# New row layout for the split activations, a contiguous wide product in the second layer, a fix-up for leading tokens, and re-budgeted SBUF pools

A Trainium2 kernel in Tile, reviewed for correctness before it was run.

## The reference

~~~python
import jax, jax.numpy as jnp
from jax import lax
import numpy as np
D_MODEL = 2048
BATCH = 1
SEQ = 256
DEPTH = 2
N_META = 16
RET_HEADS = 8
RET_DK = D_MODEL // 16
RET_DV = 2 * RET_DK
RET_QK_W = RET_HEADS * RET_DK
RET_V_W = RET_HEADS * RET_DV
CONV_W = D_MODEL
CONV_K = 3
CHUNK = 128
ROPE_BASE = 10000.0
EPS = 1e-6
N_BRANCH = 2
IN_SIZES = (RET_QK_W, RET_QK_W, RET_V_W, RET_V_W, CONV_W, CONV_W, CONV_W, CONV_W, D_MODEL, D_MODEL)
IN_COLS = RET_QK_W * 2 + RET_V_W * 2 + CONV_W * 4 + D_MODEL * 2
kernel_name = "hybrid_retention_shortconv_gated_merge"
def rms_norm(x, g):
    xf = x.astype(jnp.float32)
    y = xf * lax.rsqrt(jnp.mean(xf * xf, axis=-1, keepdims=True) + EPS)
    return (y * g.astype(jnp.float32)).astype(x.dtype)
def split_columns(proj):
    points = []
    acc = 0
    for s in IN_SIZES[:-1]:
        acc += s
        points.append(acc)
    return jnp.split(proj, points, axis=-1)
def rotary(x, pos):
    half = x.shape[-1] // 2
    inv_freq = ROPE_BASE ** (-jnp.arange(half, dtype=jnp.float32) / half)
    ang = pos.astype(jnp.float32)[:, None] * inv_freq[None, :]
    cos = jnp.cos(ang)[None, :, None, :]
    sin = jnp.sin(ang)[None, :, None, :]
    xf = x.astype(jnp.float32)
    x1, x2 = xf[..., :half], xf[..., half:]
    out = jnp.concatenate([x1 * cos - x2 * sin, x1 * sin + x2 * cos], axis=-1)
    return out.astype(x.dtype)
def retention_chunkwise(q, k, v):
    B, L, H, dk = q.shape
    dv = v.shape[-1]
    pad = (-L) % CHUNK
    padw = ((0, 0), (pad, 0), (0, 0), (0, 0))
    q, k, v = [jnp.pad(t.astype(jnp.float32), padw) for t in (q, k, v)]
    n = (L + pad) // CHUNK
    def to_chunks(t):
        return t.reshape(B, n, CHUNK, H, t.shape[-1]).transpose(1, 0, 3, 2, 4)
    qc, kc, vc = to_chunks(q), to_chunks(k), to_chunks(v)
    log_g = jnp.log(1.0 - jnp.exp2(-5.0 - jnp.arange(H, dtype=jnp.float32)))
    idx = jnp.arange(CHUNK, dtype=jnp.float32)
    diff = idx[:, None] - idx[None, :]
    decay = jnp.where(diff >= 0, jnp.exp(log_g[:, None, None] * jnp.maximum(diff, 0.0)), 0.0)
    q_decay = jnp.exp(log_g[:, None] * (idx + 1.0))[None, :, :, None]
    k_decay = jnp.exp(log_g[:, None] * (CHUNK - 1.0 - idx))[None, :, :, None]
    chunk_decay = jnp.exp(log_g * CHUNK)[None, :, None, None]
    def step(state, xs):
        qi, ki, vi = xs
        scores = jnp.einsum('bhid,bhjd->bhij', qi, ki) * decay[None]
        inner = jnp.einsum('bhij,bhjv->bhiv', scores, vi)
        cross = jnp.einsum('bhid,bhdv->bhiv', qi, state) * q_decay
        new_state = state * chunk_decay + jnp.einsum('bhjd,bhjv->bhdv', ki * k_decay, vi)
        return new_state, inner + cross
    s0 = jnp.zeros((B, H, dk, dv), jnp.float32)
    _, out = lax.scan(step, s0, (qc, kc, vc))
    out = out.transpose(1, 0, 3, 2, 4).reshape(B, n * CHUNK, H, dv)
    return out[:, pad:]
def head_group_norm(y, g):
    B, L, H, dv = y.shape
    mu = jnp.mean(y, axis=-1, keepdims=True)
    yc = y - mu
    var = jnp.mean(yc * yc, axis=-1, keepdims=True)
    yn = (yc * lax.rsqrt(var + EPS)).reshape(B, L, H * dv)
    return yn * g.astype(jnp.float32)
def causal_depthwise_conv(u, w, b):
    C = u.shape[-1]
    y = lax.conv_general_dilated(
        u, w[:, None, :].astype(u.dtype), window_strides=(1,), padding=[(CONV_K - 1, 0)],
        dimension_numbers=('NWC', 'WIO', 'NWC'), feature_group_count=C)
    return y + b.astype(u.dtype)
def hybrid_layer(h, pos, norm_g, w_in, conv_w, conv_b, gn_g, w_branch, w_out):
    B, L, _ = h.shape
    u = rms_norm(h, norm_g)
    proj = jnp.einsum('bld,de->ble', u, w_in)
    q, k, v, g_ret, c_x, c_pre, c_post, g_conv, m_ret, m_conv = split_columns(proj)
    q = rotary(q.reshape(B, L, RET_HEADS, RET_DK), pos) * (RET_DK ** -0.5)
    k = rotary(k.reshape(B, L, RET_HEADS, RET_DK), pos)
    v = v.reshape(B, L, RET_HEADS, RET_DV)
    y_ret = head_group_norm(retention_chunkwise(q, k, v), gn_g)
    y_ret = (y_ret * jax.nn.silu(g_ret.astype(jnp.float32))).astype(h.dtype)
    y_ret = jnp.einsum('blc,cd->bld', y_ret, w_branch[0])
    z = causal_depthwise_conv(c_pre * c_x, conv_w, conv_b)
    y_conv = (c_post * z) * jax.nn.silu(g_conv)
    y_conv = jnp.einsum('blc,cd->bld', y_conv, w_branch[1])
    merged = jax.nn.sigmoid(m_ret) * y_ret + jax.nn.sigmoid(m_conv) * y_conv
    return h + jnp.einsum('bld,de->ble', merged, w_out)
def setup_inputs(seed: int = 0) -> dict:
    key = jax.random.key(seed)
    ks = jax.random.split(key, 10)
    f32 = jnp.float32
    x = jax.random.normal(ks[0], (BATCH, SEQ, D_MODEL), f32)
    meta_tokens = jax.random.normal(ks[1], (N_META, D_MODEL), f32)
    norm_g = 1.0 + 0.02 * jax.random.normal(ks[2], (DEPTH, D_MODEL), f32)
    w_in = jax.random.normal(ks[3], (DEPTH, D_MODEL, IN_COLS), f32) * (D_MODEL ** -0.5)
    conv_w = jax.random.normal(ks[4], (DEPTH, CONV_K, CONV_W), f32) * (CONV_K ** -0.5)
    conv_b = 0.02 * jax.random.normal(ks[5], (DEPTH, CONV_W), f32)
    gn_g = 1.0 + 0.02 * jax.random.normal(ks[6], (DEPTH, RET_V_W), f32)
    w_branch = jax.random.normal(ks[7], (DEPTH, N_BRANCH, RET_V_W, D_MODEL), f32) * (RET_V_W ** -0.5)
    w_out = jax.random.normal(ks[8], (DEPTH, D_MODEL, D_MODEL), f32) * (D_MODEL ** -0.5)
    final_norm_g = 1.0 + 0.02 * jax.random.normal(ks[9], (D_MODEL,), f32)
    return {"x": x, "meta_tokens": meta_tokens, "norm_g": norm_g, "w_in": w_in,
            "conv_w": conv_w, "conv_b": conv_b, "gn_g": gn_g, "w_branch": w_branch,
            "w_out": w_out, "final_norm_g": final_norm_g}
def reference(x, meta_tokens, norm_g, w_in, conv_w, conv_b, gn_g, w_branch, w_out, final_norm_g):
    B = x.shape[0]
    meta = jnp.broadcast_to(meta_tokens.astype(x.dtype)[None], (B, N_META, x.shape[-1]))
    h = jnp.concatenate([meta, x], axis=1)
    pos = jnp.arange(h.shape[1], dtype=jnp.int32)
    for layer in range(DEPTH):
        h = hybrid_layer(h, pos, norm_g[layer], w_in[layer], conv_w[layer], conv_b[layer],
                         gn_g[layer], w_branch[layer], w_out[layer])
    return rms_norm(h, final_norm_g)[:, N_META:]
_drawn_inputs = setup_inputs
def setup_inputs(seed=0):
    import zlib
    import numpy as np
    out = dict(_drawn_inputs(seed))
    spreads = {}
    factors = {'conv_b': 6.171, 'gn_g': 6.209, 'final_norm_g': 2.787}
    for name, (base, spread) in spreads.items():
        noise = np.random.default_rng([zlib.crc32(name.encode()), seed]).standard_normal(out[name].shape)
        drawn = base * np.exp(spread * noise) if base else spread * noise
        out[name] = __import__('jax').numpy.asarray(drawn.astype(out[name].dtype))
    for name, factor in factors.items():
        out[name] = (out[name] * factor).astype(out[name].dtype)
    return out
~~~

## The kernel before

This version passed the check below.

~~~python
from contextlib import ExitStack
import numpy as np
import concourse.bass as bass
import concourse.tile as tile
from concourse import mybir
from concourse._compat import with_exitstack
F32 = mybir.dt.float32
F32R = mybir.dt.float32r
AF = mybir.ActivationFunctionType
ALU = mybir.AluOpType
PSUM = bass.MemoryType.PSUM
D = 2048
SEQ = 256
META = 16
L = SEQ + META
DEPTH = 2
P = 128
KC = D // P
HEADS = 8
DK = 128
DV = 256
EPS = 1e-6
HALF = KC // 2
JT = ((0, 128, 0), (128, 72, 272), (200, 72, 416))
SC = 488
FIRST, FIRST_AT = 3, (1, 0, 2)
FINAL = ((0, 2, 0), (2, 4, 0), (12, 4, 1), (6, 6, 0))
START = ((0, 1), (1, 1)) + tuple((k, 2) for k in range(2, KC, 2))
QB, KB, VB, GB, CXB, CPREB, CPOSTB, GCB, MRB, MCB = 0, 8, 16, 32, 48, 64, 80, 96, 112, 128
@with_exitstack
def hybrid_trunk(ctx: ExitStack, tc: tile.TileContext, xT, w_in, w_br, w_out, params, consts, dec, outT):
    nc = tc.nc
    cst = ctx.enter_context(tc.tile_pool(name="cst", bufs=1))
    act = ctx.enter_context(tc.tile_pool(name="act", bufs=1))
    tmp = ctx.enter_context(tc.tile_pool(name="tmp", bufs=40))
    decp = ctx.enter_context(tc.tile_pool(name="decp", bufs=2))
    scp = ctx.enter_context(tc.tile_pool(name="scp", bufs=1))
    rawp = ctx.enter_context(tc.tile_pool(name="rawp", bufs=5))
    whp = ctx.enter_context(tc.tile_pool(name="whp", bufs=5))
    wlp = ctx.enter_context(tc.tile_pool(name="wlp", bufs=5))
    psm = ctx.enter_context(tc.tile_pool(name="psm", bufs=4, space=PSUM))
    psr = ctx.enter_context(tc.tile_pool(name="psr", bufs=4, space=PSUM))
    def f32(t):
        return t.bitcast(F32)
    def new(name, cols=L):
        return tmp.tile([P, cols], F32, tag="t", name=name, padded_shape=[P, L])
    h = act.tile([P, KC, L], F32, name="h")
    pair = [act.tile([P, KC, 2, L], F32R, name=f"act{i}") for i in range(2)]
    ss = act.tile([P, L], F32, name="ss")
    par = cst.tile([P, params.shape[1]], F32, name="par")
    con = cst.tile([P, consts.shape[1]], F32, name="con")
    cosr = cst.tile([P, L], F32, name="cosr")
    sinr = cst.tile([P, L], F32, name="sinr")
    onesr = cst.tile([P, P], F32R, name="onesr")
    identr = cst.tile([P, P], F32R, name="identr")
    rs = cst.tile([P, L], F32, name="rs")
    rs2 = cst.tile([P, L], F32, name="rs2")
    zp = [cst.tile([P, L + 2], F32, name=f"zp{i}") for i in range(2)]
    nc.sync.dma_start(par, params)
    eps = cst.tile([P, 1], F32, name="eps")
    nc.vector.memset(eps, EPS)
    warm = cst.tile([P, 1], F32, name="warm")
    nc.scalar.activation(warm, eps, AF.Sqrt)
    cos = con[:, 0:L]
    sin = con[:, L:2 * L]
    ones = con[:, 2 * L:2 * L + P]
    ident = con[:, 2 * L + P:2 * L + 2 * P]
    def norm_gain(layer, k):
        return par[:, layer * KC + k:layer * KC + k + 1]
    def conv_w(layer, k, tap):
        o = 3 * KC + (layer * KC + k) * 3 + tap
        return par[:, o:o + 1]
    def conv_b(layer, k):
        o = 9 * KC + layer * KC + k
        return par[:, o:o + 1]
    def gn_gain(layer, k):
        o = 11 * KC + layer * KC + k
        return par[:, o:o + 1]
    def load(src, cols, nb=1):
        full = [P, HALF * P]
        raw = rawp.tile([P, cols], F32, name="raw", padded_shape=full)
        nc.sync.dma_start(raw if nb == 1 else raw.rearrange("p (b c) -> p b c", b=nb), src)
        wh = whp.tile([P, cols], F32R, name="wh", padded_shape=full)
        wl = wlp.tile([P, cols], F32R, name="wl", padded_shape=full)
        return raw, wh, wl
    def cut(raw, wh, wl):
        nc.scalar.copy(wh, raw)
        nc.vector.tensor_tensor(out=wl, in0=raw, in1=f32(wh), op=ALU.subtract)
        return wh, wl
    def split(src):
        return [cut(*load(src[:, j * HALF * P:(j + 1) * HALF * P], HALF * P)) for j in range(2)]
    def product(parts, mov, c0, spare=False, narrow=False):
        n = L - c0
        ps = psr.tile([P, 512], F32, name="pr") if spare else psm.tile([P, 512], F32, name="ps")
        if 2 * n <= 512 and not narrow:
            both = ps.rearrange("p (s n) -> p s n", s=2)
            for k in range(KC):
                wh, wl = parts[k // HALF]
                o = (k % HALF) * P
                nc.tensor.matmul(
                    both, wh[:, o:o + P], mov[:, k, :, c0:L], start=(k == 0), stop=False, skip_group_check=True
                )
                nc.tensor.matmul(
                    ps[:, :n], wl[:, o:o + P], mov[:, k, 0, c0:L],
                    start=False, stop=(k == KC - 1), skip_group_check=True,
                )
            b, a = new("pb", n), new("pa", n)
            nc.scalar.copy(b, ps[:, n:])
            nc.vector.tensor_tensor(out=a, in0=ps[:, :n], in1=b, op=ALU.add)
            return a
        for k in range(KC):
            wh, wl = parts[k // HALF]
            o = (k % HALF) * P
            for i, (w, m) in enumerate(((wh, 0), (wh, 1), (wl, 0))):
                nc.tensor.matmul(
                    ps[:, :n], w[:, o:o + P], mov[:, k, m, c0:L],
                    start=(k == 0 and i == 0), stop=(k == KC - 1 and i == 2),
                )
        return ps[:, :n]
    def split_act(dst, k, c0, src):
        hi, lo = dst[:, k, 0, c0:L], dst[:, k, 1, c0:L]
        nc.scalar.copy(hi, src)
        nc.vector.tensor_tensor(out=lo, in0=src, in1=f32(hi), op=ALU.subtract)
    def tt(out, a, b, op=ALU.mult):
        nc.vector.tensor_tensor(out=out, in0=a, in1=b, op=op)
    def norm_input(layer, dst, k, c0):
        gain_input(layer, dst, k, c0)
        sum_squares(k, c0)
    def gain_input(layer, dst, k, c0):
        g = norm_gain(layer, k)
        hk = h[:, k, c0:L]
        hi, lo = dst[:, k, 0, c0:L], dst[:, k, 1, c0:L]
        nc.scalar.activation(hi, hk, AF.Copy, scale=g)
        nc.vector.scalar_tensor_tensor(out=lo, in0=hk, scalar=g, in1=f32(hi), op0=ALU.mult, op1=ALU.subtract)
    def sum_squares(k, c0):
        if k == 0:
            nc.scalar.activation(ss[:, c0:L], h[:, k, c0:L], AF.Square)
        else:
            sq = new("sq", L - c0)
            nc.scalar.activation(sq, h[:, k, c0:L], AF.Square)
            if k == KC - 2:
                nc.scalar.activation(warm, sq[:, :1], AF.Sqrt)
            if k == KC - 1:
                last_sq.append(sq)
            else:
                nc.gpsimd.tensor_tensor(out=ss[:, c0:L], in0=ss[:, c0:L], in1=sq, op=ALU.add)
    last_sq = []
    def token_scale(c, sq):
        n = c.stop - c.start
        ps = psr.tile([P, 512], F32, name="pr")[:, :n]
        nc.tensor.matmul(ps, ones, ss[:, c], start=True, stop=False)
        nc.tensor.matmul(ps, ones, sq, start=False, stop=True)
        sd = new("sd", n)
        nc.scalar.activation(sd, ps, AF.Sqrt, bias=eps, scale=256.0 / D)
        nc.vector.reciprocal(rs[:, c], sd)
    blocks = []
    hooks = {}
    def block(src, mov, c0, done):
        blocks.append((src, mov, c0, done))
    def after_last(fn):
        hooks.setdefault(len(blocks) - 1, []).append(fn)
    def newr(name, cols):
        return tmp.tile([P, cols], F32R, tag="t", name=name, padded_shape=[P, L])
    def halves(a, cols):
        hi, lo = newr("hi", cols), newr("lo", cols)
        nc.scalar.copy(hi, a)
        tt(lo, a, f32(hi), ALU.subtract)
        return hi, lo
    def products3(out, w, m, stop=True):
        for i, (a, b) in enumerate(((0, 0), (0, 1), (1, 0))):
            nc.tensor.matmul(out, w[a], m[b], start=(i == 0), stop=(stop and i == 2))
    def retention(layer, hd, i0, u, y):
        st = {}
        def rot(name):
            def done(ps):
                c0 = 0 if name == "k" else i0
                a, b = new("rot_a", L - c0), new(name, L - c0)
                tt(a, ps, cosr[:, c0:L])
                tt(b[0:64], ps[64:128], sinr[64:128, c0:L])
                tt(b[64:128], ps[0:64], sinr[0:64, c0:L])
                tt(b, a, b, ALU.add)
                st[name] = b
                cut_at = P if name == "k" else L - i0
                st[name + "r"] = halves(b[:, :cut_at], cut_at)
            return done
        def val(c):
            def done(ps):
                v = new("vT")
                tt(v, ps, rs)
                st["v", c] = halves(v, L)
            return done
        def gate(c):
            def done(ps):
                g, s, t = new("gs", L - i0), new("sg", L - i0), new("gt", L - i0)
                tt(g, ps, rs[:, i0:L])
                nc.scalar.activation(s, g, AF.Sigmoid)
                nc.vector.scalar_tensor_tensor(
                    out=t, in0=g, scalar=gn_gain(layer, 2 * hd + c), in1=s, op0=ALU.mult, op1=ALU.mult
                )
                st["g", c] = t
            return done
        def scores():
            dt = decp.tile([P, SC], F32, name="dec")
            nc.gpsimd.dma_start(dt, dec[hd])
            ps = psr.tile([P, 512], F32, name="pr")
            sc = scp.tile([P, SC], F32, name="sc")
            products3(ps[:, i0:L], st["kr"], st["qr"])
            for j0, nj, o in JT[1:]:
                lo = max(j0, i0)
                o += lo - j0
                nc.tensor.matmul(
                    ps[:nj, o:o + L - lo], st["k"][:, j0:j0 + nj], st["q"][:, lo - i0:L - i0],
                    start=True, stop=True,
                )
            tt(sc[:, i0:L], ps[:, i0:L], dt[:, i0:L])
            tt(sc[:72, L:SC], ps[:72, L:SC], dt[:72, L:SC])
            st["sc"] = sc
            st["scr"] = halves(sc[:, i0:L], L - i0)
            pv = [psr.tile([P, 512], F32, name="pr") for _ in range(2)]
            vt = [pv[0][:, :DV], pv[0][:, DV:], pv[1][:, :DV]]
            for n, (j0, nj, _) in enumerate(JT):
                for c in range(2):
                    for i, part in enumerate(st["v", c]):
                        nc.tensor.matmul(
                            vt[n][:nj, c * P:(c + 1) * P], part[:, j0:j0 + nj], identr,
                            start=(i == 0), stop=(i == 1),
                        )
            vv = []
            for n, (j0, nj, _) in enumerate(JT):
                v, sm = new("v", DV), new("vsum", 1)
                nc.scalar.activation(v[:nj], vt[n][:nj], AF.Copy, accum_out=sm[:nj])
                nc.vector.tensor_scalar(
                    out=v[:nj], in0=v[:nj], scalar1=float(DV), scalar2=sm[:nj], op0=ALU.mult, op1=ALU.subtract
                )
                vv.append(v)
            st["vr"] = halves(vv[0], DV)
            st["vc"] = vv
        def outputs():
            for c in range(2):
                ps = psr.tile([P, 512], F32, name="pr")
                products3(
                    ps[:, :L - i0], [v[:, c * P:(c + 1) * P] for v in st["vr"]], st["scr"], stop=False
                )
                for n, (j0, nj, o) in enumerate(JT):
                    if n > 0:
                        nc.tensor.matmul(
                            ps[:, j0 - i0:L - i0], st["vc"][n][:nj, c * P:(c + 1) * P],
                            st["sc"][:nj, o:o + L - j0], start=False, stop=(n == 2),
                        )
                sq = new("ysq", L - i0)
                nc.scalar.activation(sq, ps[:, :L - i0], AF.Square)
                st["y", c], st["sq", c] = ps[:, :L - i0], sq
            sq = st["sq", 0]
            nc.gpsimd.tensor_tensor(out=sq, in0=sq, in1=st["sq", 1], op=ALU.add)
            st["sq"] = halves(sq, L - i0)
        def normed():
            ps = psr.tile([P, 512], F32, name="pr")[:, :L - i0]
            for i, part in enumerate(st["sq"]):
                nc.tensor.matmul(ps, onesr, part, start=(i == 0), stop=(i == 1))
            sd, rg = new("ysd", L - i0), new("rg", L - i0)
            nc.scalar.activation(sd, ps, AF.Sqrt, bias=eps)
            nc.vector.reciprocal(rg, sd)
            for c in range(2):
                a = new("yn", L - i0)
                tt(a, st["y", c], rg)
                tt(a, a, st["g", c])
                split_act(y, 2 * hd + c, i0, a)
        wl = w_in[layer]
        block(wl[KB + hd], u, 0, rot("k"))
        block(wl[QB + hd], u, i0, rot("q"))
        if pend:
            after_last(pend.pop())
        block(wl[VB + 2 * hd], u, 0, val(0))
        block(wl[VB + 2 * hd + 1], u, 0, val(1))
        block(wl[GB + 2 * hd], u, i0, gate(0))
        after_last(scores)
        block(wl[GB + 2 * hd + 1], u, i0, gate(1))
        after_last(outputs)
        pend.append(normed)
    def sig_gate(dst, k, i0):
        def done(ps):
            g = new("gs", L - i0)
            tt(g, ps, rs[:, i0:L])
            dst[k] = s = new("sgate", L - i0)
            nc.scalar.activation(s, g, AF.Sigmoid)
        return done
    def conv(layer, k, i0, u, y):
        z0 = max(i0 - 2, 0)
        st = {}
        def cx(ps):
            st["x"] = a = new("cx", L - z0)
            tt(a, ps, rs2[:, z0:L])
        def cpre(ps):
            z = zp[k % 2]
            tt(z[:, 2 + z0:], ps, st["x"])
            a = new("cz", L - i0)
            nc.vector.tensor_scalar(
                out=a, in0=z[:, 2 + i0:], scalar1=conv_w(layer, k, 2), scalar2=conv_b(layer, k),
                op0=ALU.mult, op1=ALU.add,
            )
            for t in (1, 0):
                nc.vector.scalar_tensor_tensor(
                    out=a, in0=z[:, t + i0:t + L], scalar=conv_w(layer, k, t), in1=a, op0=ALU.mult, op1=ALU.add
                )
            st["z"] = a
        def gc(ps):
            g, s = new("gs", L - i0), new("sg", L - i0)
            tt(g, ps, rs[:, i0:L])
            nc.scalar.activation(s, g, AF.Sigmoid)
            tt(g, g, rs[:, i0:L])
            tt(g, g, st["z"])
            tt(g, g, s)
            st["g"] = g
        def cpost(ps):
            a = new("yc", L - i0)
            tt(a, ps, st["g"])
            split_act(y, k, i0, a)
        wl = w_in[layer]
        block(wl[CXB + k], u, z0, cx)
        block(wl[CPREB + k], u, z0, cpre)
        block(wl[GCB + k], u, i0, gc)
        block(wl[CPOSTB + k], u, i0, cpost)
    pend = []
    for layer in range(DEPTH):
        last = layer == DEPTH - 1
        i0 = META if last else 0
        u, y = pair[layer % 2], pair[1 - layer % 2]
        for hd in range(HEADS):
            retention(layer, hd, i0, u, y)
        acc, gm = {}, {}
        for k in range(KC):
            block(w_in[layer][MRB + k], u, i0, sig_gate(acc, k, i0))
            if pend:
                after_last(pend.pop())
        def gated(k):
            def done(ps, acc=acc):
                tt(acc[k], ps, acc[k])
            return done
        for k in range(KC):
            block(w_br[layer][0][k], y, i0, gated(k))
        for k in range(KC):
            conv(layer, k, i0, u, y)
        for k in range(KC):
            block(w_in[layer][MCB + k], u, i0, sig_gate(gm, k, i0))
        def merge(k):
            def done(ps, acc=acc, gm=gm, u=u, i0=i0):
                tt(gm[k], ps, gm[k])
                tt(acc[k], acc[k], gm[k], ALU.add)
                split_act(u, k, i0, acc[k])
            return done
        for k in range(KC):
            block(w_br[layer][1][k], y, i0, merge(k))
        def residual(k):
            def done(ps, layer=layer, last=last, y=y, i0=i0):
                hk = h[:, k, i0:L]
                tt(hk, ps, hk, ALU.add)
                if last:
                    sum_squares(k, i0)
                    nc.vector.tensor_scalar_mul(hk, hk, norm_gain(DEPTH, k))
                else:
                    norm_input(layer + 1, y, k, 0)
            return done
        for k in range(KC):
            block(w_out[layer][k], u, i0, residual(k))
    per_layer = len(blocks) // DEPTH
    def layer_scales():
        token_scale(slice(0, L), last_sq.pop())
        tt(cosr, rs, cos)
        tt(sinr, rs, sin)
        tt(rs2, rs, rs)
    for layer in range(1, DEPTH):
        hooks.setdefault(layer * per_layer, []).insert(0, layer_scales)
    srcs = w_in[0][0:KB * FIRST:KB].rearrange("b p c -> p b c")
    first = []
    pss = [psm.tile([P, 512], F32, name="ps") for _ in range(FIRST)]
    for k0, nk in START:
        cols = FIRST * nk * P
        nc.sync.dma_start(h[:, k0:k0 + nk, :], xT[:, k0:k0 + nk, :])
        w = load(srcs[:, :, k0 * P:(k0 + nk) * P], cols, FIRST)
        for k in range(k0, k0 + nk):
            gain_input(0, pair[0], k, 0)
        wh, wl = cut(*w)
        for k in range(k0, k0 + nk):
            sum_squares(k, 0)
        for n in range(FIRST):
            for k in range(k0, k0 + nk):
                o = (nk * FIRST_AT[n] + k - k0) * P
                for j, (w, m) in enumerate(((wh, 0), (wh, 1), (wl, 0))):
                    nc.tensor.matmul(
                        pss[n][:, :L], w[:, o:o + P], pair[0][:, k, m, :],
                        start=(k == 0 and j == 0), stop=(k == KC - 1 and j == 2),
                    )
        if k0 == 2:
            for z in zp:
                nc.gpsimd.memset(z, 0.0)
    nc.sync.dma_start(con, consts)
    ready = {FIRST: split(blocks[FIRST][0])}
    layer_scales()
    for b in range(FIRST):
        blocks[b][3](pss[b][:, :L])
    ready[FIRST + 1] = split(blocks[FIRST + 1][0])
    nc.scalar.copy(onesr, ones)
    nc.scalar.copy(identr, ident)
    for b, (_, mov, c0, done) in list(enumerate(blocks))[FIRST:]:
        ps = product(ready.pop(b), mov, c0, spare=(b == FIRST + 1), narrow=(b == len(blocks) - 1))
        if b + 2 < len(blocks):
            ready[b + 2] = split(blocks[b + 2][0])
        for fn in hooks.get(b, ()):
            fn()
        done(ps)
    half = SEQ // 2
    sq = last_sq.pop()
    for j in range(2):
        c = slice(META + j * half, META + (j + 1) * half)
        token_scale(c, sq[:, j * half:(j + 1) * half])
        for i, (k, n, eng) in enumerate(FINAL):
            hk = h[:, k:k + n, c]
            scale = rs[:, c].unsqueeze(1).broadcast_to([P, n, half])
            (nc.vector, nc.gpsimd)[eng].tensor_tensor(out=hk, in0=hk, in1=scale, op=ALU.mult)
            (nc.sync, nc.scalar)[i % 2].dma_start(outT[:, k:k + n, j * half:(j + 1) * half], hk)
def _constants():
    half = DK // 2
    inv = (np.float32(10000.0) ** (-np.arange(half, dtype=np.float32) / np.float32(half))).astype(np.float32)
    ang = (np.arange(L, dtype=np.float32)[:, None] * inv[None, :]).astype(np.float32).T.astype(np.float64)
    cos = np.concatenate([np.cos(ang), np.cos(ang)])
    sin = np.concatenate([np.sin(ang), -np.sin(ang)])
    consts = np.concatenate([cos, sin, np.full((P, P), 1.0 / DV), np.eye(P)], axis=1).astype(np.float32)
    dec = np.zeros((HEADS, P, SC), np.float64)
    for hd in range(HEADS):
        log_g = np.log(1.0 - 2.0 ** (-5.0 - hd))
        for j0, nj, o in JT:
            diff = np.arange(j0, L)[None, :] - np.arange(j0, j0 + nj)[:, None]
            dec[hd, :nj, o:o + L - j0] = np.where(diff >= 0, np.exp(log_g * np.maximum(diff, 0)), 0.0)
    return consts, (dec * (DK ** -0.5 / DV)).astype(np.float32)
def _chunks(a):
    a = np.asarray(a)
    return np.moveaxis(a.reshape(*a.shape[:-1], KC, P), -1, 0)
def _blocked(w):
    w = np.asarray(w)
    lead, e = w.shape[:-2], w.shape[-1]
    n = len(lead)
    w = w.reshape(*lead, KC, P, e // P, P)
    w = w.transpose(*range(n), n + 2, n + 1, n, n + 3)
    return np.ascontiguousarray(w).reshape(*lead, e // P, P, KC * P)
def kernel(x, meta_tokens, norm_g, w_in, conv_w, conv_b, gn_g, w_branch, w_out, final_norm_g):
    import concourse.bacc as bacc
    from concourse.bass_utils import run_bass_kernel_spmd
    tokens = np.concatenate([np.asarray(meta_tokens), np.asarray(x)[0]], axis=0)
    xT = np.ascontiguousarray(tokens.T.reshape(KC, P, L).transpose(1, 0, 2))
    params = np.concatenate(
        [
            _chunks(norm_g).reshape(P, -1),
            _chunks(final_norm_g).reshape(P, -1),
            _chunks(conv_w).transpose(0, 1, 3, 2).reshape(P, -1),
            _chunks(conv_b).reshape(P, -1),
            _chunks(gn_g).reshape(P, -1),
        ],
        axis=1,
    )
    consts, dec = _constants()
    arrays = {
        "xT": xT,
        "w_in": _blocked(w_in),
        "w_br": _blocked(w_branch),
        "w_out": _blocked(w_out),
        "params": np.ascontiguousarray(params),
        "consts": consts,
        "dec": dec,
    }
    nc = bacc.Bacc("TRN2", target_bir_lowering=False, num_devices=1)
    args = [
        nc.dram_tensor(f"in_{n}", a.shape, mybir.dt.from_np(a.dtype), kind="ExternalInput").ap()
        for n, a in arrays.items()
    ]
    args.append(nc.dram_tensor("outT", (P, KC, SEQ), F32, kind="ExternalOutput").ap())
    with tile.TileContext(nc) as tc:
        hybrid_trunk(tc, *args)
    r = run_bass_kernel_spmd(nc, [{f"in_{n}": a for n, a in arrays.items()}], core_ids=[0])
    outT = np.asarray(r.results[0]["outT"])
    return np.ascontiguousarray(outT.transpose(2, 1, 0)).reshape(1, SEQ, D)
~~~

## The change

The high and low halves of each activation chunk now share one 576-column row, so that in the second layer the 256 output tokens' high and low parts form one contiguous 512-column moving operand. The low parts of the sixteen meta tokens go after the main run, tokens 14 and 15 first, so the three-pass products for c0 = 0 and c0 = 14 can also read one contiguous low run. Their low product lands shifted in PSUM, and a small copy and add folds the spilled columns back into place. The pools are reordered and `tmp` drops from 40 to 38 buffers to pay for the wider rows.

~~~diff
--- before.py
+++ after.py
@@ -22,31 +22,36 @@
 EPS = 1e-6
 HALF = KC // 2
 JT = ((0, 128, 0), (128, 72, 272), (200, 72, 416))
 SC = 488
+ROW = 576
+ALL = (0, 288)
+HI, LO = 32, 288
+CARRY = 2
 FIRST, FIRST_AT = 3, (1, 0, 2)
 FINAL = ((0, 2, 0), (2, 4, 0), (12, 4, 1), (6, 6, 0))
 START = ((0, 1), (1, 1)) + tuple((k, 2) for k in range(2, KC, 2))
 QB, KB, VB, GB, CXB, CPREB, CPOSTB, GCB, MRB, MCB = 0, 8, 16, 32, 48, 64, 80, 96, 112, 128
 @with_exitstack
 def hybrid_trunk(ctx: ExitStack, tc: tile.TileContext, xT, w_in, w_br, w_out, params, consts, dec, outT):
     nc = tc.nc
-    cst = ctx.enter_context(tc.tile_pool(name="cst", bufs=1))
     act = ctx.enter_context(tc.tile_pool(name="act", bufs=1))
-    tmp = ctx.enter_context(tc.tile_pool(name="tmp", bufs=40))
-    decp = ctx.enter_context(tc.tile_pool(name="decp", bufs=2))
-    scp = ctx.enter_context(tc.tile_pool(name="scp", bufs=1))
     rawp = ctx.enter_context(tc.tile_pool(name="rawp", bufs=5))
     whp = ctx.enter_context(tc.tile_pool(name="whp", bufs=5))
     wlp = ctx.enter_context(tc.tile_pool(name="wlp", bufs=5))
+    cst = ctx.enter_context(tc.tile_pool(name="cst", bufs=1))
+    tmp = ctx.enter_context(tc.tile_pool(name="tmp", bufs=38))
+    decp = ctx.enter_context(tc.tile_pool(name="decp", bufs=2))
+    scp = ctx.enter_context(tc.tile_pool(name="scp", bufs=1))
+    fix = ctx.enter_context(tc.tile_pool(name="fix", bufs=2))
     psm = ctx.enter_context(tc.tile_pool(name="psm", bufs=4, space=PSUM))
     psr = ctx.enter_context(tc.tile_pool(name="psr", bufs=4, space=PSUM))
     def f32(t):
         return t.bitcast(F32)
     def new(name, cols=L):
         return tmp.tile([P, cols], F32, tag="t", name=name, padded_shape=[P, L])
+    pair = [act.tile([P, KC, ROW], F32R, name=f"act{i}") for i in range(2)]
     h = act.tile([P, KC, L], F32, name="h")
-    pair = [act.tile([P, KC, 2, L], F32R, name=f"act{i}") for i in range(2)]
     ss = act.tile([P, L], F32, name="ss")
     par = cst.tile([P, params.shape[1]], F32, name="par")
     con = cst.tile([P, consts.shape[1]], F32, name="con")
     cosr = cst.tile([P, L], F32, name="cosr")
@@ -88,51 +93,72 @@
         nc.vector.tensor_tensor(out=wl, in0=raw, in1=f32(wh), op=ALU.subtract)
         return wh, wl
     def split(src):
         return [cut(*load(src[:, j * HALF * P:(j + 1) * HALF * P], HALF * P)) for j in range(2)]
-    def product(parts, mov, c0, spare=False, narrow=False):
+    def product(parts, layer, mov, c0, spare=False, narrow=False):
         n = L - c0
         ps = psr.tile([P, 512], F32, name="pr") if spare else psm.tile([P, 512], F32, name="ps")
-        if 2 * n <= 512 and not narrow:
-            both = ps.rearrange("p (s n) -> p s n", s=2)
+        if layer and c0 == META and not narrow:
             for k in range(KC):
                 wh, wl = parts[k // HALF]
                 o = (k % HALF) * P
                 nc.tensor.matmul(
-                    both, wh[:, o:o + P], mov[:, k, :, c0:L], start=(k == 0), stop=False, skip_group_check=True
+                    ps, wh[:, o:o + P], mov[:, k, HI:HI + 2 * n], start=(k == 0), stop=False, skip_group_check=True
                 )
                 nc.tensor.matmul(
-                    ps[:, :n], wl[:, o:o + P], mov[:, k, 0, c0:L],
+                    ps[:, :n], wl[:, o:o + P], mov[:, k, HI:HI + n],
                     start=False, stop=(k == KC - 1), skip_group_check=True,
                 )
             b, a = new("pb", n), new("pa", n)
             nc.scalar.copy(b, ps[:, n:])
             nc.vector.tensor_tensor(out=a, in0=ps[:, :n], in1=b, op=ALU.add)
             return a
+        at = 0 if not layer else META - c0
         for k in range(KC):
             wh, wl = parts[k // HALF]
             o = (k % HALF) * P
-            for i, (w, m) in enumerate(((wh, 0), (wh, 1), (wl, 0))):
+            if layer:
+                hi, lo = mov[:, k, HI - META + c0:HI - META + L], mov[:, k, LO:LO + n]
+            else:
+                hi, lo = (mov[:, k, a + c0:a + L] for a in ALL)
+            for i, (w, m) in enumerate(((wh, hi), (wh, lo), (wl, hi))):
+                o0 = at if i == 1 else 0
                 nc.tensor.matmul(
-                    ps[:, :n], w[:, o:o + P], mov[:, k, m, c0:L],
-                    start=(k == 0 and i == 0), stop=(k == KC - 1 and i == 2),
-                )
+                    ps[:, o0:o0 + n], w[:, o:o + P], m,
+                    start=(k == 0 and i == 0), stop=(k == KC - 1 and i == 2), skip_group_check=True,
+                )
+        if at:
+            t = fix.tile([P, META], F32, name="fix")
+            nc.scalar.copy(t[:, :at], ps[:, n:n + at])
+            nc.vector.tensor_tensor(out=ps[:, at - CARRY:at], in0=ps[:, at - CARRY:at], in1=t[:, :CARRY], op=ALU.add)
+            if at > CARRY:
+                nc.vector.tensor_tensor(out=ps[:, :at - CARRY], in0=ps[:, :at - CARRY], in1=t[:, CARRY:at], op=ALU.add)
         return ps[:, :n]
-    def split_act(dst, k, c0, src):
-        hi, lo = dst[:, k, 0, c0:L], dst[:, k, 1, c0:L]
+    def parts_of(dst, k, layer):
+        if not layer:
+            return ((0, L, ALL[1]),), ALL[0]
+        low = ((META, SEQ, LO), (META - CARRY, CARRY, LO + SEQ), (0, META - CARRY, LO + SEQ + CARRY))
+        return low, HI - META
+    def split_act(layer, dst, k, c0, src):
+        low, h0 = parts_of(dst, k, layer)
+        hi = dst[:, k, h0 + c0:h0 + L]
+        _, n, o = low[0]
         nc.scalar.copy(hi, src)
-        nc.vector.tensor_tensor(out=lo, in0=src, in1=f32(hi), op=ALU.subtract)
+        nc.vector.tensor_tensor(out=dst[:, k, o:o + n], in0=src, in1=f32(hi), op=ALU.subtract)
     def tt(out, a, b, op=ALU.mult):
         nc.vector.tensor_tensor(out=out, in0=a, in1=b, op=op)
-    def norm_input(layer, dst, k, c0):
-        gain_input(layer, dst, k, c0)
-        sum_squares(k, c0)
-    def gain_input(layer, dst, k, c0):
+    def norm_input(layer, dst, k):
+        gain_input(layer, dst, k)
+        sum_squares(k, 0)
+    def gain_input(layer, dst, k):
         g = norm_gain(layer, k)
-        hk = h[:, k, c0:L]
-        hi, lo = dst[:, k, 0, c0:L], dst[:, k, 1, c0:L]
-        nc.scalar.activation(hi, hk, AF.Copy, scale=g)
-        nc.vector.scalar_tensor_tensor(out=lo, in0=hk, scalar=g, in1=f32(hi), op0=ALU.mult, op1=ALU.subtract)
+        low, h0 = parts_of(dst, k, layer)
+        nc.scalar.activation(dst[:, k, h0:h0 + L], h[:, k, :], AF.Copy, scale=g)
+        for t, n, o in low:
+            nc.vector.scalar_tensor_tensor(
+                out=dst[:, k, o:o + n], in0=h[:, k, t:t + n], scalar=g, in1=f32(dst[:, k, h0 + t:h0 + t + n]),
+                op0=ALU.mult, op1=ALU.subtract,
+            )
     def sum_squares(k, c0):
         if k == 0:
             nc.scalar.activation(ss[:, c0:L], h[:, k, c0:L], AF.Square)
         else:
@@ -263,9 +289,9 @@
             for c in range(2):
                 a = new("yn", L - i0)
                 tt(a, st["y", c], rg)
                 tt(a, a, st["g", c])
-                split_act(y, 2 * hd + c, i0, a)
+                split_act(layer, y, 2 * hd + c, i0, a)
         wl = w_in[layer]
         block(wl[KB + hd], u, 0, rot("k"))
         block(wl[QB + hd], u, i0, rot("q"))
         if pend:
@@ -313,9 +339,9 @@
             st["g"] = g
         def cpost(ps):
             a = new("yc", L - i0)
             tt(a, ps, st["g"])
-            split_act(y, k, i0, a)
+            split_act(layer, y, k, i0, a)
         wl = w_in[layer]
         block(wl[CXB + k], u, z0, cx)
         block(wl[CPREB + k], u, z0, cpre)
         block(wl[GCB + k], u, i0, gc)
@@ -342,12 +368,12 @@
             conv(layer, k, i0, u, y)
         for k in range(KC):
             block(w_in[layer][MCB + k], u, i0, sig_gate(gm, k, i0))
         def merge(k):
-            def done(ps, acc=acc, gm=gm, u=u, i0=i0):
+            def done(ps, layer=layer, acc=acc, gm=gm, u=u, i0=i0):
                 tt(gm[k], ps, gm[k])
                 tt(acc[k], acc[k], gm[k], ALU.add)
-                split_act(u, k, i0, acc[k])
+                split_act(layer, u, k, i0, acc[k])
             return done
         for k in range(KC):
             block(w_br[layer][1][k], y, i0, merge(k))
         def residual(k):
@@ -357,9 +383,9 @@
                 if last:
                     sum_squares(k, i0)
                     nc.vector.tensor_scalar_mul(hk, hk, norm_gain(DEPTH, k))
                 else:
-                    norm_input(layer + 1, y, k, 0)
+                    norm_input(layer + 1, y, k)
             return done
         for k in range(KC):
             block(w_out[layer][k], u, i0, residual(k))
     per_layer = len(blocks) // DEPTH
@@ -377,18 +403,18 @@
         cols = FIRST * nk * P
         nc.sync.dma_start(h[:, k0:k0 + nk, :], xT[:, k0:k0 + nk, :])
         w = load(srcs[:, :, k0 * P:(k0 + nk) * P], cols, FIRST)
         for k in range(k0, k0 + nk):
-            gain_input(0, pair[0], k, 0)
+            gain_input(0, pair[0], k)
         wh, wl = cut(*w)
         for k in range(k0, k0 + nk):
             sum_squares(k, 0)
         for n in range(FIRST):
             for k in range(k0, k0 + nk):
                 o = (nk * FIRST_AT[n] + k - k0) * P
                 for j, (w, m) in enumerate(((wh, 0), (wh, 1), (wl, 0))):
                     nc.tensor.matmul(
-                        pss[n][:, :L], w[:, o:o + P], pair[0][:, k, m, :],
+                        pss[n][:, :L], w[:, o:o + P], pair[0][:, k, ALL[m]:ALL[m] + L],
                         start=(k == 0 and j == 0), stop=(k == KC - 1 and j == 2),
                     )
         if k0 == 2:
             for z in zp:
@@ -401,9 +427,9 @@
     ready[FIRST + 1] = split(blocks[FIRST + 1][0])
     nc.scalar.copy(onesr, ones)
     nc.scalar.copy(identr, ident)
     for b, (_, mov, c0, done) in list(enumerate(blocks))[FIRST:]:
-        ps = product(ready.pop(b), mov, c0, spare=(b == FIRST + 1), narrow=(b == len(blocks) - 1))
+        ps = product(ready.pop(b), b // per_layer, mov, c0, spare=(b == FIRST + 1), narrow=(b == len(blocks) - 1))
         if b + 2 < len(blocks):
             ready[b + 2] = split(blocks[b + 2][0])
         for fn in hooks.get(b, ()):
             fn()
~~~

## The check

The check is the build for the chip, then a run in the instruction-level simulator with its race detector on. The run must end, and the outputs must be finite and agree with the reference within bounds. The ways it can end:

A. it passes
B. a data race: two accesses to the same memory (SBUF, PSUM or DRAM) that nothing orders, a PSUM bank conflict among them
C. a semaphore race: a wait that different increments can meet, or an increment or clear that is not ordered with a wait and can change what the wait sees
D. deadlock or hang: instructions wait on each other for ever, whether the build finds the cycle, the simulator stops, or the run times out
E. NaN or inf turns up in an output or on the way
F. wrong values: finite, but they differ from the reference by more than the check allows
G. a read of memory that was never written or still holds another tile's data, or an access out of bounds
H. the build refuses the kernel: no space, an operand or instruction that the hardware rules do not allow, or a check of the builder such as low-precision accumulation
I. the chip stops the program with an error

## The review, before the run

**Row layout.** In layer 0, high is at 0..271 and low at 288..559, and c0 is always 0 because `i0` and `z0` are both 0. In layer 1, token t's high part is at 16 + t, filling 16..287. Low holds tokens 16..271 at 288..543, tokens 14 and 15 at 544..545, and tokens 0..13 at 546..559. `parts_of` writes exactly these ranges and 559 < 576. The wide read `mov[:, k, HI:HI + 2 * n]` covers 32..543, all written, including when only `split_act` with c0 = 16 filled the row. Safe.

**Which layout each buffer has.** Layer 0's `residual` calls `norm_input(layer + 1, y, k)`, so `pair[1]` gets the layer-1 layout and becomes layer 1's `u`. `merge` binds `layer=layer`. Each layer has 48+16+16+64+16+16+16 = 192 blocks, so `b // per_layer` gives the right layout for every block.

**Shifted low product, the least trusted place.**
- For c0 = 0, n = 272 and `at` = 16. High reads 16..287 into `ps[:, 0:272]`. Low reads 288..559 into `ps[:, 16:288]`.
- Columns 16..271 receive tokens 16..271, which matches. Columns 272..287 receive tokens 14, 15, 0..13.
- The fix adds `t[:, :2]` to columns 14..15 and `t[:, 2:16]` to 0..13. Correct.
- For c0 = 14, n = 258 and `at` = 2. High reads 30..287 and low reads 288..545 into 2..259. Columns 258..259 go back to 0..1. Correct.
- For c0 = 16 in the narrow last block, `at` = 0 and no fix runs.

**PSUM bits.** The k = 0 high matmul has `start=True` and covers 0..n-1. The low one has `start=False` and reaches n..n+at-1, which the start write did not touch. The Trainium skill's PSUM page says a first matmul clears the written bits of the whole 2 KiB bank, so those columns are overwritten once and then accumulated. Stale contents do not enter. Each matmul overlaps its predecessor in columns, which keeps the accumulation order. The group check is skipped, as the earlier wide path already did while reading columns that its stop matmul did not cover.

**Ordering of the fix.** ScalarE copies `ps[:, n:n + at]` after the last low matmul. The adds depend on `t`, so VectorE touches the bank only after ScalarE has read it. Each add has one PSUM and one SBUF input, with fp32 in-place output. The consumer's read of `ps` overlaps the adds' output and is tracked. `fix` has two slots and short lifetimes.

**Slots in `tmp`.** The peak is in layer 1: 16 `acc` and up to 16 `gm`. The last `MCB` block has 31 gates plus `pb`, `pa`, `gs` and `sgate`, at most 35. The `merge` blocks have 32 plus `pb` and `pa`, so 34. Retention stays in the low twenties. 38 suffices, and program order is always feasible. PSUM stays at 4 + 4 banks.

**SBUF bytes per partition.**
- `act` 73,728 + 17,408 + 1,088 = 92,224.
- Weight pools 61,440; `cst` 11,608; `tmp` 38 × 1,088 = 41,344.
- `decp` 3,904; `scp` 1,952; `fix` 128.
- The sum is 212,600, or about 212,704 with 32-byte rounding. The skill's SBUF page leaves about 208 KiB, 212,992 bytes. It fits with under 400 bytes spare; 39 buffers would not. This margin is the main build risk.

**Other checks.** All matmul column starts and counts are even, and the output never exceeds 512 fp32 columns. The start loop reads `ALL[m]:ALL[m] + L`, matching layer 0's writes. The generator unpacking of `ALL` yields two slices. Reuse of `pair` between phases is as before and tracked by tile. Numerically only the order of one addition changes, for sixteen or two columns.

Chances: A 86%, B 1%, C 0.5%, D 2%, E 1%, F 3%, G 1.5%, H 4.5%, I 0.5%.

Forecast: A

## The result

The version passed the check. It also gave the right result on a Trainium2 chip.

## Why

**Two layouts, one rule each.** `parts_of` is the only place that decides where a part is written, and its callers pass the layer that will read the row.
- Layer 0's `residual` writes `pair[1]` through `norm_input(layer + 1, y, k)`, so the chunk is already in layer-1 form when layer 1 takes it as `u`.
- The reading side uses `b // per_layer`, with 192 blocks per layer.
- Passing `layer` instead of `layer + 1` to `norm_input` would have used layer 0's gain and put high at 0..271 and low at 288..559 in plain token order. Layer 1 would then have read token t's high part from column 16 + t: the wrong tokens, and at columns 272..287 memory of `pair[1]` that nothing had written.

**The wide product.** For c0 = 16, n = 256 and the moving slice is columns 32..543. High tokens 16..271 sit at 32..287 and low tokens 16..271 at 288..543, so the halves meet with no gap. The result fills 512 fp32 columns, exactly one bank. `split_act` writes just these columns, so the meta columns of `y`, which layer 1 does not write, are never read on this path.

**The shifted low product.** High goes to `ps[:, 0:n]` and low to `ps[:, at:at + n]`.
- With c0 = 0, `at` is 16. Columns 16..271 get their own tokens, and columns 272..287 collect tokens 14, 15, 0..13.
- With c0 = 14, `at` is 2. Columns 258..259 collect tokens 14 and 15.
- The order "14, 15 first" is what lets one layout serve both cases: low columns 544..545 must hold 14 and 15 for c0 = 14. Storing the meta tokens as 0..15 would have given tokens 0 and 1 there.
- The two adds place `t[:, :CARRY]` at `at - CARRY` and the rest at 0, which matches both cases.

**The PSUM written-bits.** Only the first high matmul has `start=True`. By the Trainium skill's PSUM page, that clears the bits of the whole bank over the quadrants written. The spill columns n..n+at-1 are therefore overwritten by the first low matmul and accumulated after it. Setting start on the first low matmul as well would have cleared the bits of the high product: that matmul itself would have overwritten columns at..n-1 of the partial sum, and the next one columns 0..at-1.

**Order of the fix.** ScalarE's `nc.scalar.copy(t[:, :at], ps[:, n:n + at])` follows the matmuls that wrote those columns. The last `wl` matmul writes other columns of the same bank, so its order before the copy rests on Tile's tracking by bank. VectorE's adds read `t`, so they cannot touch the bank while the copy reads it. Each add takes one PSUM operand and one SBUF operand. Adding two PSUM slices directly would have broken the one-PSUM-input rule stated on the same page.

**Space.** The pools come to 212,600 bytes per partition, about 212,704 with rounding to 32 bytes, against about 212,992 usable by the SBUF page. Keeping 40 `tmp` buffers would have needed 2,176 bytes more, and even 39 would not fit by this count (not run). The counted `tmp` peak is 35: 16 `acc`, 15 finished `gm` and four temporaries in the last `MCB` block.

**Not settled.** No run shows the allocator's exact total, the true peak of `tmp` under the scheduler's order, or any of the slips above. Whether the new layout is faster is also not shown.

## On a chip

A simulator pass alone leaves open what the bank holds and which bits are set when a kernel starts on silicon, which the PSUM skill page describes; bank conflicts are among the things the check's race detector looks for. Here the chip run also gave the right result, which fits the code: the first matmul of each product carries `start=True`, and the fix-up's adds depend on the copy through `t`.

## The review in hindsight

The forecast was right. The deciding step was the column count of the shifted product, "Columns 272..287 receive tokens 14, 15, 0..13", worked for c0 = 0 and c0 = 14 and matched against the two adds. The bit argument for the spill columns and the byte sum of the pools closed the other two serious doubts.

One statement was too narrow. "Numerically only the order of one addition changes" understates the regrouping. For the first `at` columns, the `wh` times low products of all 16 chunks now accumulate apart in the spill columns and join the rest once at the end. Before, they were interleaved into the same accumulator. The forecast does not depend on it, since only fp32 summation order changes.

The claim about `tmp`, "program order is always feasible", rests on a count by hand; the passing build agrees with it.

## What to carry to other kernels

When a layout is repacked so that one slice serves several start offsets, write out the column of every token for each offset in use and match writer, reader and fix-up. When an accumulating matmul reaches columns its group's first matmul did not write, check that the first matmul's start clears the whole bank over every quadrant the group writes, that no later matmul into that bank and those quadrants sets start while the group is open, and that a reader of those columns is ordered after the group's last matmul into the bank, even one that does not write them. Re-add the bytes per partition whenever a row grows, and count the live tiles before reducing a pool.
